# A change to a kernel

A Trainium2 kernel in Tile. Each change is traced through the code before it is run; then its result is given, and at the end why.

## The inputs

From the reference program:

~~~python
D_MODEL = 1024
BATCH = 1
SEQ = 512
DEPTH = 2
DEC_BATCH = 8
DEC_SEQ = 1
PAST_LEN = 2048
PAGE_SIZE = 128
N_A_LAYERS = DEPTH // 2
N_B_LAYERS = DEPTH - N_A_LAYERS
POOL_WINDOWS = (2, 4, 8, 16)
N_POOL_GROUPS = len(POOL_WINDOWS)
POOL_GROUP = D_MODEL // N_POOL_GROUPS
POOL_BUF = max(POOL_WINDOWS) - 1
HEAD_DIM = 64
N_HEADS = D_MODEL // HEAD_DIM
N_KV_HEADS = 4
GROUP = N_HEADS // N_KV_HEADS
KV_DIM = N_KV_HEADS * HEAD_DIM
WINDOW = 128
BLOCK = WINDOW
ROT_DIM = HEAD_DIM // 4
ROPE_THETA = 500000.0
D_FF = 2816
EPS = 1e-5
kernel_name = 'yoco_pool_swa_sink_macaron_step'
_drawn_inputs = setup_inputs
def setup_inputs(seed: int = 0) -> dict:
    key = jax.random.key(seed)
    ks = jax.random.split(key, 20)
    f32 = jnp.float32
    wb = min(WINDOW, PAST_LEN)
    nrm = lambda k, s, sc: jax.random.normal(k, s, f32) * sc
    return {
        'x_prompt': nrm(ks[0], (BATCH, SEQ, D_MODEL), 1.0),
        'x_sample': nrm(ks[1], (DEC_BATCH, DEC_SEQ, D_MODEL), 1.0),
        'state_pool': nrm(ks[2], (N_A_LAYERS, DEC_BATCH, POOL_BUF, D_MODEL), 1.0),
        'cache_k_win': nrm(ks[3], (DEC_BATCH, wb, N_KV_HEADS, HEAD_DIM), 1.0),
        'cache_v_win': nrm(ks[4], (DEC_BATCH, wb, N_KV_HEADS, HEAD_DIM), 1.0),
        'norm_g': 1.0 + nrm(ks[5], (DEPTH, 3, D_MODEL), 0.05),
        'ffn_w_gate': nrm(ks[6], (DEPTH, 2, D_MODEL, D_FF), D_MODEL ** -0.5),
        'ffn_w_up': nrm(ks[7], (DEPTH, 2, D_MODEL, D_FF), D_MODEL ** -0.5),
        'ffn_w_down': nrm(ks[8], (DEPTH, 2, D_FF, D_MODEL), D_FF ** -0.5),
        'pool_w': nrm(ks[9], (N_A_LAYERS, N_POOL_GROUPS, POOL_GROUP, POOL_GROUP), POOL_GROUP ** -0.5),
        'pool_scale': 1.0 + nrm(ks[10], (N_A_LAYERS, D_MODEL), 0.1),
        'kv_norm_g': 1.0 + nrm(ks[11], (D_MODEL,), 0.05),
        'w_kv': nrm(ks[12], (D_MODEL, 2 * KV_DIM), D_MODEL ** -0.5),
        'w_q': nrm(ks[13], (N_B_LAYERS, D_MODEL, N_HEADS * HEAD_DIM), D_MODEL ** -0.5),
        'w_o': nrm(ks[14], (N_B_LAYERS, N_HEADS * HEAD_DIM, D_MODEL), (N_HEADS * HEAD_DIM) ** -0.5),
        'attn_sinks': nrm(ks[15], (N_B_LAYERS, N_HEADS), 0.5),
        'final_norm_g': 1.0 + nrm(ks[16], (D_MODEL,), 0.05),
    }
def setup_inputs(seed=0):
    import zlib
    import numpy as np
    out = dict(_drawn_inputs(seed))
    spreads = {}
    factors = {'attn_sinks': 8.0}
    for name, (base, spread) in spreads.items():
        noise = np.random.default_rng([zlib.crc32(name.encode()), seed]).standard_normal(out[name].shape)
        drawn = base * np.exp(spread * noise) if base else spread * noise
        out[name] = __import__('jax').numpy.asarray(drawn.astype(out[name].dtype))
    for name, factor in factors.items():
        out[name] = (out[name] * factor).astype(out[name].dtype)
    return out
~~~

## The kernel

This version passes the check below. Parts that the changes do not touch are left out, as marked.

~~~python
import math
from contextlib import ExitStack
import numpy as np
import concourse.bass as bass
import concourse.tile as tile
from concourse import mybir
from concourse.masks import make_identity
from concourse._compat import with_exitstack
F32 = mybir.dt.float32
F32R = mybir.dt.float32r
I32 = mybir.dt.int32
AF = mybir.ActivationFunctionType
ALU = mybir.AluOpType
AX = mybir.AxisListType
P = 128
D = 1024
KT = 8
FF = 2816
SP = 512
NS = 8
TOK = SP + NS
TW = TOK + NS
H = TOK // 2
PARTS = (8, 8, 6)
LAG = 2
NPL = (2, 2, 2, 2)
HD = 64
NB = SP // P
WINS = (2, 4, 8, 16)
EPS = 1e-5
PAST = 2048
NEG = -1.0e30
C_MASK = 0
C_COS = C_MASK + 512
C_SIN = C_COS + TOK
C_SEL = C_SIN + TOK
C_AB = C_SEL + 32
C_END = C_AB + 2
B_G = 0
B_S = 512
B_T = 520
B_W = 776
def shape_constants():
    c = np.zeros((P, C_END), np.float32)
    q = np.arange(P)[:, None]
    j = np.arange(256)[None, :]
    ok = (j > q) & (j <= q + P)
    c[:, C_MASK : C_MASK + 256] = np.where(j <= q, 0.0, NEG)
    c[:, C_MASK + 256 : C_MASK + 512] = np.where(ok, 0.0, NEG)
    pos = np.concatenate([np.arange(SP), np.full(NS, PAST)]).astype(np.float32)
    inv = np.power(500000.0, -np.arange(8) * (2.0 / 16)).astype(np.float32)
    ang = (inv[:, None] * pos[None, :]).astype(np.float32).astype(np.float64)
    cos, sin = np.cos(ang), np.sin(ang)
    c[:, C_COS : C_COS + TOK] = 1.0
# ... lines 55 to 78 left out
def rows(raw):
    return raw.rearrange("p k c -> p (k c)").rearrange("p (r k c) -> p r k c", r=2, k=KT)
class Weights:
    def __init__(self, nc, rawp, splp, chunks_ahead, ahead):
        self.nc, self.rawp, self.splp = nc, rawp, splp
        self.ca, self.ahead = chunks_ahead, ahead
        self.chunks, self.items = [], []
        self.nl = self.na = self.ns = self.ng = 0
        self.late = None
    def chunk(self, *dmas):
        self.chunks.append([list(dmas), None, None])
        return len(self.chunks) - 1
    def piece(self, ch, view):
        self.items.append([ch, view, None])
    def last(self):
        if self.late is not None:
            self.piece(*self.late)
            self.late = None
    def load(self, i):
        while self.nl <= min(i, len(self.chunks) - 1):
            self.begin(len(self.chunks[self.nl][0]))
            self.nl += 1
    def begin(self, n):
        c = self.chunks[self.nl]
        if c[1] is None:
            c[1] = self.rawp.tile([P, KT, 256], F32, tag="raw", name=f"raw{self.nl}")
        for f in c[0][:n]:
            f(c[1])
        c[0] = c[0][n:]
    def add_up(self, i):
        while self.na <= min(i, len(self.chunks) - 1):
            c = self.chunks[self.na]
            if c[2]:
                c[2](c[1])
            self.na += 1
    def sums(self, ch, again):
        G, V, tmp = self.nc.gpsimd, self.nc.vector, {}
        def blk(raw, r, c):
            return rows(raw)[:, r - 1, 4 * c - 4 : 4 * c, :]
        def loaded(raw):
            s1 = self.splp.tile([P, 4, P], F32, tag="S", name="S", bufs=4)
            tmp[1] = s1
            again(s1)
            G.dma_start(s1, blk(raw, 2, 2), accum_op=ALU.add)
            G.dma_start(blk(raw, 2, 1), blk(raw, 1, 1), accum_op=ALU.add)
        self.chunks[ch][2] = loaded
        def s2(raw):
            V.tensor_tensor(blk(raw, 1, 1), blk(raw, 1, 1), tmp[1], op=ALU.add)
            return blk(raw, 1, 1)
        def s4(raw):
            V.tensor_tensor(blk(raw, 1, 2), blk(raw, 1, 2), blk(raw, 1, 1), op=ALU.add)
            return blk(raw, 1, 2)
        self.piece(ch, lambda raw: blk(raw, 1, 1))
        self.piece(ch, lambda raw: tmp[1])
        self.last()
        self.piece(ch, s2)
        self.piece(ch, lambda raw: blk(raw, 1, 2))
        self.piece(ch, s4)
        self.piece(ch, lambda raw: blk(raw, 2, 1))
        self.late = (ch, lambda raw: blk(raw, 2, 2))
    def _split(self, i):
        nc = self.nc
        while self.ns <= min(i, len(self.items) - 1):
# ... lines 142 to 146 left out
            wh = self.splp.tile([P, 4, P], F32R, tag="wh", name="wh")
            wl = self.splp.tile([P, 4, P], F32R, tag="wl", name="wl")
# ... lines 149 to 159 left out
    def get(self):
        self._split(self.ng)
        w = self.items[self.ng][2]
        self.ng += 1
        return w
    def prefetch(self):
        self._split(self.ng - 1 + self.ahead)
@with_exitstack
def yoco_step(ctx, tc, ins, outs):
# ... lines 169 to 172 left out
    V, S, T = nc.vector, nc.scalar, nc.tensor
    cp = ctx.enter_context(tc.tile_pool(name="cp", bufs=1))
    big = ctx.enter_context(tc.tile_pool(name="big", bufs=8))
    rawp = ctx.enter_context(tc.tile_pool(name="rawp", bufs=3))
    splp = ctx.enter_context(tc.tile_pool(name="splp", bufs=6))
    psp = ctx.enter_context(tc.tile_pool(name="psp", bufs=4, space=bass.MemoryType.PSUM))
    cnt = [0]
    def duo():
        cnt[0] += 1
        return psp.tile([P, 2, 512], F32, tag="ps", name=f"ps{cnt[0]}")
    def ps():
        return duo()[:, 0, :]
    def pair(tags, shape, dtype=F32R):
        return tuple(big.tile(shape, dtype, tag=t, name=t) for t in tags)
    XX, TT, HH = ("xh", "xl"), ("th", "tl"), ("hh", "hl")
    def split(dst, src, scale=None):
        hi, lo = dst
        if scale is None:
            S.activation(hi, src, AF.Copy)
            V.tensor_tensor(lo, src, hi.bitcast(F32), op=ALU.subtract)
        else:
            S.activation(hi, src, AF.Copy, scale=scale)
            V.scalar_tensor_tensor(lo, src, scale, hi.bitcast(F32), op0=ALU.mult, op1=ALU.subtract)
    def later(ins):
        return tc.keep_in_program_order(ins)
    W = Weights(nc, rawp, splp, 2, 5)
    def ld(dst, src):
        return lambda raw: later(nc.sync.dma_start(dst(raw), src))
    def plain(ch, kt, col):
        n = (kt + 1) // 2
        for k0, k1 in ((0, n), (n, kt)):
            W.piece(ch, lambda raw, k0=k0, k1=k1: raw[:, k0:k1, col : col + P])
            W.last()
# ... lines 206 to 275 left out
    ident = cp.tile([P, P], F32, name="ident")
    make_identity(nc, ident)
    ones = cp.tile([P, P], F32, name="ones")
    V.memset(ones, 1.0)
    acc = cp.tile([P, TW], F32, name="acc")
    V.memset(acc[:, TOK:], 0.0)
    x = [cp.tile([P, TOK], F32, name=f"x{k}") for k in range(KT)]
    gT = cp.tile([P, 72], F32, name="gT")
    def gcol(n, k):
        return gT[:, n * 8 + k : n * 8 + k + 1]
    N_KV, N_FIN, N_PS = 6, 7, 8
    r_tok = cp.tile([P, 8], F32, name="r_tok")
    R = cp.tile([P, TOK], F32, name="R")
    def hcols(t, hf):
        return t[:, hf * H : (hf + 1) * H]
    def halves(t):
        return t.rearrange("p (h c) -> p h c", h=2)
    def square(k, pool, tag, order=lambda ins: ins):
        sq = pool.tile([P, TOK], F32, tag=tag, name="sq", bufs=1 if tag == "rp0" else 2)
        S.activation(sq, x[k], AF.Square)
        if k == 0:
            order(V.tensor_copy(acc[:, :TOK], sq))
        else:
            order(V.tensor_tensor(acc[:, :TOK], acc[:, :TOK], sq, op=ALU.add))
    pss_ = [None]
    nsb = [4]
    def rstd_tok():
        pss_[0] = duo()
        pss = pss_[0][:, 0, :]
        for t in range(5):
            lo = t * P if t < 4 else 400
            T.matmul(pss[:, t : t + 1], acc[:, lo : lo + P], ones[:, 0:1], start=True, stop=True)
        v = cp.tile([P, 5], F32, tag="nv", name="nv")
        y = cp.tile([P, 5], F32, tag="ny", name="ny")
        t1 = cp.tile([P, 5], F32, tag="nt", name="nt")
        V.tensor_scalar(v, pss[:, :5], 1.0 / D, EPS, op0=ALU.mult, op1=ALU.add)
        V.tensor_scalar(y.bitcast(I32), v.bitcast(I32), 1, None, op0=ALU.arith_shift_right)
        V.tensor_scalar(y.bitcast(I32), y.bitcast(I32), -1.0, float(0x5F3759DF), op0=ALU.mult, op1=ALU.add)
        for it in range(3):
            V.tensor_tensor(t1, y, y, op=ALU.mult)
            V.scalar_tensor_tensor(t1, t1, -0.5, v, op0=ALU.mult, op1=ALU.mult)
            o = r_tok[:, :5] if it == 2 else y
            V.scalar_tensor_tensor(o, t1, 1.5, y, op0=ALU.add, op1=ALU.mult)
    def rstd_all(pool):
        dg2 = pool.tile([P, NS], F32, tag="dg2", name="dg2", bufs=1)
        pr, pr2 = pss_[0][:, 1, :], pss_[0][:, 0, 8 : 8 + NS]
        for t in range(4):
            dg = pool.tile([P, P], F32, tag="dg", name="dg", bufs=4)
            V.tensor_scalar(dg, ident, r_tok[:, t : t + 1], None, op0=ALU.mult)
            T.matmul(pr[:, t * P : (t + 1) * P], ones, dg, start=True, stop=True)
        V.tensor_scalar(dg2, ident[:, 112:120], r_tok[:, 4:5], None, op0=ALU.mult)
        T.matmul(pr2, ones, dg2, start=True, stop=True)
        S.copy(R[:, :SP], pr)
        S.copy(R[:, SP:], pr2)
    def terms(w, xx):
        return ((w[0], xx[0]), (w[0], xx[1]), (w[1], xx[0]))
    def mm(w, kk, mov, banks, first, last, halves=(0, 1)):
        for i, (a, b) in enumerate(terms(w, mov)):
            for hf in halves:
                T.matmul(
                    banks[:, hf, :H],
                    a[:, kk, :],
                    hcols(b, hf),
                    start=(first and i == 0),
                    stop=(last and i == 2),
                )
    def mm_tile(mov, banks, prefetch=True):
        nk = len(mov)
        n = (nk + 1) // 2
        for k0, k1 in ((0, n), (n, nk)):
            w = W.get()
            if prefetch:
                W.prefetch()
            for k in range(k0, k1):
                mm(w, k - k0, mov[k], banks, k == 0, k == nk - 1)
    def product(mov, bank, more=False):
        w = W.get()
        W.prefetch()
        for kk in range(4):
            for i, (a, b) in enumerate(terms(w, mov[kk])):
                T.matmul(
                    bank[:, :H],
                    a[:, kk, :],
                    b,
                    start=(not more and kk == 0 and i == 0),
                    stop=(kk == 3 and i == 2),
                    skip_group_check=more,
                )
    def hidden(g, hs):
        hp = pair(hs.tags, [P, TOK])
        split(hp, g)
        hs.append(hp)
    class Hidden(list):
        def __init__(self, tags):
            self.tags = tags
    def plain_tile(tmp, mov, hs, hooks):
        pg, pu = duo(), duo()
        for k0 in (0, 4):
            for banks in (pg, pu):
                w = W.get()
                W.prefetch()
                for k in range(k0, k0 + 4):
                    mm(w, k - k0, mov[k], banks, k == 0, k == KT - 1)
                if hooks:
                    hooks.pop(0)()
        g = tmp.tile([P, TOK], F32, tag="g", name="g")
        t = tmp.tile([P, TOK], F32, tag="t", name="t")
        V.tensor_tensor(halves(g), pg[:, :, :H], halves(R), op=ALU.mult)
        S.activation(t, g, AF.Silu)
        V.scalar_tensor_tensor(halves(g), pu[:, :, :H], -1.0, halves(t), op0=ALU.mult, op1=ALU.mult)
        hidden(g, hs)
    unfinished = []
    def finish():
        if unfinished:
            unfinished.pop()()
    def strassen_tile(tmp, xx, tt, hs):
        B = lambda src, ks, hf: [tuple(hcols(z, hf) for z in src[k]) for k in ks]
        lo, up = range(4), range(4, 8)
        g = tmp.tile([P, TOK], F32, tag="g", name="g")
        t = tmp.tile([P, TOK], F32, tag="t", name="t")
        sa = tmp.tile([P, TOK], F32, tag="sa", name="sa")
        sb = tmp.tile([P, H], F32, tag="sb", name="sb", bufs=nsb[0])
        a, c = duo()[:, 0, :], duo()
        product(B(xx, lo, 0), a)
        S.copy(hcols(sa, 0), a[:, :H])
        product(B(tt, lo, 0), c[:, 1, :])
        S.copy(sb, c[:, 1, :H])
        finish()
        product(B(tt, lo, 1), a, True)
        S.copy(hcols(sa, 1), a[:, :H])
        product(B(xx, up, 0), c[:, 0, :])
        product(B(xx, up, 1), c[:, 1, :], True)
        V.tensor_tensor(halves(g), halves(sa), c[:, :, :H], op=ALU.add)
        V.tensor_tensor(g, g, R, op=ALU.mult)
        S.activation(t, g, AF.Silu)
        product(B(tt, up, 0), a, True)
        V.tensor_tensor(sb, sb, a[:, :H], op=ALU.add)
        def rest():
            V.tensor_tensor(hcols(g, 1), sb, hcols(t, 1), op=ALU.mult)
            product(B(tt, up, 1), a, True)
            V.tensor_tensor(hcols(g, 0), a[:, :H], hcols(t, 0), op=ALU.mult)
            hidden(g, hs)
        unfinished.append(rest)
    def sums(tmp, n, tt):
        for k in range(4):
            xa = tmp.tile([P, TOK], F32, tag="sa", name="xa")
            xb = tmp.tile([P, TOK], F32, tag="sa", name="xb")
            for kk, xn in ((k, xa), (k + 4, xb)):
                S.activation(xn, x[kk], AF.Copy, scale=gcol(n, kk))
            t12 = tmp.tile([P, TOK], F32, tag="sb", name="t12", bufs=nsb[0])
            t34 = tmp.tile([P, TOK], F32, tag="sb", name="t34", bufs=nsb[0])
            b11, b12, b21, b22 = hcols(xa, 0), hcols(xa, 1), hcols(xb, 0), hcols(xb, 1)
            t1, t2, t3, t4 = hcols(t12, 0), hcols(t12, 1), hcols(t34, 0), hcols(t34, 1)
            V.tensor_tensor(t1, b11, b12, op=ALU.subtract)
            V.scalar_tensor_tensor(t2, t1, -1.0, b22, op0=ALU.mult, op1=ALU.subtract)
            tt[k] = pair(TT, [P, TOK])
            split(tt[k], t12)
            yield
            V.tensor_tensor(t3, b22, b12, op=ALU.subtract)
            V.scalar_tensor_tensor(t4, t2, -1.0, b21, op0=ALU.mult, op1=ALU.subtract)
            tt[k + 4] = pair(TT, [P, TOK])
            split(tt[k + 4], t34)
            yield
    def ffn(fi, tmp, mov, hooks, tt, tags, after, before_last=None):
        j = 0
        for pi, n in enumerate(PARTS):
            last = pi == len(PARTS) - 1
            hs = Hidden(tags)
            for _ in range(n):
                if j < NPL[fi]:
                    plain_tile(tmp, mov, hs, hooks)
                else:
                    while hooks:
                        hooks.pop(0)()
                    strassen_tile(tmp, mov, tt, hs)
                j += 1
            nk = (n + 1) // 2
            for m0 in range(0, KT, 2):
                banks = {m: duo() for m in (m0, m0 + 1)}
                if m0 == 0:
                    late = []
                    for m in (0, 1):
                        for k0, k1 in ((0, nk), (nk, n)):
                            w = W.get()
                            for k in range(k0, min(k1, n - 1)):
                                mm(w, k - k0, hs[k], banks[m], k == 0, False)
                            finish()
                        late.append((w, m))
                    for w, m in late:
                        mm(w, n - 1 - nk, hs[n - 1], banks[m], False, True)
                    W.prefetch()
                for m in (m0, m0 + 1):
                    if m0:
                        mm_tile(hs, banks[m])
                    u = tmp.tile([P, TOK], F32, tag="sb", name="u", bufs=nsb[0])
                    V.tensor_tensor(halves(u), banks[m][:, :, :H], halves(R), op=ALU.mult)
                    V.scalar_tensor_tensor(x[m], u, -0.5, x[m], op0=ALU.mult, op1=ALU.add)
                    if last:
                        if before_last is not None:
                            next(before_last, None)
                        after(m)
    def ff_pool():
        return tc.tile_pool(name="ff", bufs=2)
    def deferred(n, tmp, tag, tags, lst, w=TOK):
        def f(k):
            z = pair(tags, [P, w])
            split(tuple(a[:, :TOK] for a in z), x[k], gcol(n, k))
            lst.append(z)
            square(k, tmp, tag)
        return f
    def start_hooks(tmp, n, tt):
        steps = sums(tmp, n, tt)
        step = lambda: next(steps, None)
        return [step, rstd_tok, lambda: rstd_all(tmp)] + [step] * 8
    mov1 = []
    with ff_pool() as tmp:
        grow = tmp.tile([72, P], F32, tag="g", name="grow")
        nc.scalar.dma_start(grow[0:48, :], norm_g.rearrange("l n (k p) -> (l n k) p", p=P))
        xs = [big.tile([NS, 512], F32, tag=t, name="xs") for t in HH]
        for i in range(2):
            nc.scalar.dma_start(xs[i], x_sample[:, 0, i * 512 : (i + 1) * 512])
        nc.scalar.dma_start(grow[48:56, :], kv_norm_g.rearrange("(k p) -> k p", p=P))
        nc.scalar.dma_start(grow[56:64, :], final_norm_g.rearrange("(k p) -> k p", p=P))
        nc.scalar.dma_start(grow[64:72, :], pool_scale.rearrange("l (k p) -> (l k) p", p=P))
        sinks = cp.tile([P, 64], F32, name="sinks")
        nsinks = cp.tile([P, 64], F32, name="nsinks")
        sink_s = cp.tile([P, 2], F32, name="sink_s")
        sraw = cp.tile([P, 16], F32, name="sraw")
        xv = x_prompt[0].rearrange("(b p) c -> p b c", p=P)
        xt = {}
        for c in range(4):
            for b2 in range(2):
                xt[c, b2] = big.tile([P, 2, 256], F32, tag=TT[b2], name="xt")
                eng = nc.scalar if b2 and c < 2 else nc.sync
                later(eng.dma_start(xt[c, b2], xv[:, 2 * b2 : 2 * b2 + 2, c * 256 : (c + 1) * 256]))
            if c in (0, 2):
                W.begin(2)
        W.load(2)
        mov0, tt = [], {}
        for k in range(KT):
            if k == 0:
                pg = duo()
                T.transpose(pg[:, 0, :72], grow, ident[:72, :72])
                S.copy(gT, pg[:, 0, :72])
                px = pg[:, 1, :]
                for i in range(KT):
                    o = px[:, i * NS : (i + 1) * NS]
                    T.transpose(o, xs[i // 4][:, (i % 4) * P : (i % 4 + 1) * P], ident[:NS, :NS])
            pk = ps()
            for b in range(NB):
# ... lines 526 to 538 left out
        sel = cp.tile([P, 34], F32, name="sel")
        sts = cp.tile([P, KT, NS], F32, name="sts")
        def pool_prep():
            wp3 = pool_w[0].rearrange("g (k p) c -> p (g k) c", p=P)
            def raw(shape, src):
                r = splp.tile(shape, F32, tag="S", name="pr", bufs=4)
                nc.scalar.dma_start(r, src)
                return r
            st = [raw([120, 512], state_pool[0, :, :, i * 512 : (i + 1) * 512].rearrange("b r c -> (b r) c")) for i in (0, 1)]
            nc.scalar.dma_start(sel, consts[:, C_SEL : C_SEL + 34])
            pst = ps()
            for k in range(KT):
                T.matmul(
                    pst[:, k * NS : (k + 1) * NS],
                    st[k // 4][:, (k % 4) * P : (k % 4 + 1) * P],
                    sel[:120, (k // 2) * NS : (k // 2 + 1) * NS],
                    start=True,
                    stop=True,
                )
            V.tensor_copy(sts, pst[:, : KT * NS].rearrange("p (k s) -> p k s", k=KT))
            yield
            raws = []
            for i in range(4):
                raws.append(raw([P, 2, 256], wp3[:, 2 * i : 2 * i + 2, :]))
            for i in range(4):
                prep["w", i] = pair(TT, [P, 2, 256])
                split(prep["w", i], raws[i])
                raws.append(raw([P, 512], bands[:, i, :512]))
                yield
            for i in range(4):
                G = big.tile([P, B_T], F32R, tag="th", name="G")
                S.activation(G[:, :512], raws[4 + i], AF.Copy)
                prep["G", i] = G
                raws.append(raw([P, B_W - 512], bands[:, i, 512:]))
            yield
            for i in range(4):
                S.activation(prep["G", i][:, 512:], raws[8 + i][:, : B_T - 512], AF.Copy)
                bt = big.tile([P, 2, 256], F32R, tag="tl", name="bt")
                split((bt[:, 0, :], bt[:, 1, :]), raws[8 + i][:, B_T - 512 :])
                prep["T", i] = bt
                if i % 2:
                    yield
        ffn(0, tmp, mov0, start_hooks(tmp, 0, tt), tt, HH, deferred(1, tmp, "g", XX, mov1, TW), pool_prep())
    with tc.tile_pool(name="pm", bufs=2) as pm:
        for k in range(KT):
            split(tuple(z[:, TOK:TW] for z in mov1[k]), sts[:, k, :])
        tok0 = (0, 128, 256, 384, 400)
        r5 = pm.tile([P, 1], F32, name="r5", bufs=1)
        def zt(gi):
            pd = duo()
            banks = [pd[:, 0, :], pd[:, 1, :], ps()]
            wh, wl = prep["w", gi]
            views = []
            for tau in range(5):
                o = banks[tau // 2][:, (tau % 2) * 256 : (tau % 2) * 256 + 256]
                views.append(o)
                n = 0
                for kk in range(2):
                    xh, xl = mov1[2 * gi + kk]
                    s = slice(tok0[tau], tok0[tau] + P)
                    for a, b in ((xh, wh), (xh, wl), (xl, wh)):
                        T.matmul(o, a[:, s], b[:, kk, :], start=(n == 0), stop=(n == 5))
                        n += 1
            return views
        def zt_evac(views):
            zh = pm.tile([P, 5, 256], F32R, tag="zh", name="zh")
            zl = pm.tile([P, 5, 256], F32R, tag="zl", name="zl")
            for tau in range(5):
                split((zh[:, tau, :], zl[:, tau, :]), views[tau], r_tok[:, tau : tau + 1] if tau < 4 else r5)
            return zh, zl
        def band(gi, zz):
            zh, zl = zz
            Gt, (th, tl) = prep["G", gi], (prep["T", gi][:, 0, :], prep["T", gi][:, 1, :])
            G = lambda c: Gt[:, B_G + c : B_G + c + 256]
# ... lines 613 to 640 left out
        mov2 = []
        hx = pm.tile([P, KT, P], F32, name="hx", bufs=1)
# ... lines 643 to 646 left out
        z1 = zt(1)
        V.tensor_scalar(r5, r_tok[:, 4:5], sel[:, 32:33], sel[:, 33:34], op0=ALU.mult, op1=ALU.add)
        e0 = zt_evac(z0)
        z2 = zt(2)
# ... lines 651 to 658 left out
        for m in range(KT):
            square(m, pm, "sq", later)
        for a in range(2):
            pt = ps()
            for k in range(4):
                T.transpose(pt[:120, k * P : (k + 1) * P], hx[:, a * 4 + k, 0:120], ident)
            hrow = splp.tile([120, 512], F32, tag="S", name="hrow", bufs=4)
            S.activation(hrow, pt[:120, :], AF.Copy, scale=r_tok[:120, 4:5])
            cols = slice(a * 512, (a + 1) * 512)
            nc.gpsimd.dma_start(pool_prompt[0, 0, :, cols], hrow[97:112, :])
            nc.gpsimd.dma_start(pool_sample[0, :, 14, cols], hrow[112:120, :])
    movk = []
    with ff_pool() as tmp:
        later(nc.sync.dma_start(pool_sample[0, :, 0:14, :], state_pool[0, :, 1:15, :]))
        for dst, src in ((k_win_s, cache_k), (v_win_s, cache_v)):
            later(
                nc.sync.dma_start(
                    dst[:, 0:127].rearrange("b s g d -> b s (g d)"), src[:, 1:128].rearrange("b s g d -> b s (g d)")
                )
            )
        later(nc.sync.dma_start(sraw, attn_sinks.broadcast_to([P, 16])))
        for b in range(NS):
            later(nc.sync.dma_start(sink_s[b * 16 : (b + 1) * 16, 0:1], attn_sinks.rearrange("l h -> h l")))
        tt = {}
        ffn(1, tmp, mov2, start_hooks(tmp, 2, tt), tt, HH, deferred(N_KV, tmp, "g", XX, movk))
    kvs = ExitStack()
    kvp = kvs.enter_context(tc.tile_pool(name="kvp", bufs=1))
    kT = [kvp.tile([P, TOK], F32, tag="kT", name=f"kT{g}", bufs=2) for g in range(2)]
    vtok = kvp.tile([P, NB, 256], F32, name="vtok")
    knew = kvp.tile([NS, 256], F32, name="knew")
    vnew = kvp.tile([NS, 256], F32, name="vnew")
    swap = [i + 8 if i < 8 else i - 8 if i < 16 else i for i in range(32)]
    def rope(out, banks, cosr, sinr, pool, tags):
        n = 1 if tags[0] == "rp0" else 2
        raw = pool.tile([P, TOK], F32, tag=tags[0], name="rp0", bufs=n)
        sw = pool.tile([P, TOK], F32, tag=tags[1], name="rp1", bufs=n)
        S.copy(halves(raw), banks[:, :, :H])
        V.tensor_tensor(halves(out), banks[:, :, :H], halves(cosr), op=ALU.mult)
        V.stream_shuffle(sw, raw, swap)
        V.tensor_tensor(sw, sw, sinr, op=ALU.mult)
        V.tensor_tensor(out, out, sw, op=ALU.add)
    mov4 = []
    nsb[0] = 3
    with ff_pool() as tmp:
        s4 = sinks.rearrange("p (g i b e) -> p g i b e", g=2, i=4, b=4)
        sr = sraw.rearrange("p (g e i) -> p g i e", g=2, e=2)
        for b in range(4):
            for g in range(2):
                V.tensor_copy(s4[:, g, :, b, :], sr[:, g])
        V.tensor_scalar(nsinks, sinks, -1.0, None, op0=ALU.mult)
        V.tensor_scalar(sink_s[:, 1:2], sink_s[:, 0:1], -1.0, None, op0=ALU.mult)
        cs = rawp.tile([P, 2, TOK], F32, tag="raw", name="cs")
        nc.scalar.dma_start(cs.rearrange("p a t -> p (a t)"), consts[:, C_COS : C_COS + 2 * TOK])
        def kv_pass(after):
            banks = [duo() for _ in range(2)]
            for k0 in (0, 4):
                ws = [W.get(), W.get()]
                W.prefetch()
                for k in range(k0, k0 + 4):
                    for w, bk in zip(ws, banks):
                        mm(w, k - k0, movk[k], bk, k == 0, k == KT - 1)
                    after(k)
            return banks
        def during_k(k):
            if k == 1:
                rstd_tok()
            if k == 3:
                rstd_all(tmp)
        mov3, tt = [], {}
        steps = sums(tmp, 3, tt)
        def during_v(k):
            mov3.append(pair(HH, [P, TOK]))
            split(mov3[k], x[k], gcol(3, k))
            if k >= 4:
                next(steps)
        kb = kv_pass(during_k)
        for i in range(2):
# ... lines 736 to 739 left out
        vT = [tmp.tile([P, TOK], F32, tag="g", name="vT") for g in range(2)]
        for g in range(2):
            V.tensor_tensor(halves(vT[g]), vb[g][:, :, :H], halves(R), op=ALU.mult)
        def outputs():
            win = tmp.tile([P, 256], F32, tag="t", name="win")
            pk = ps()
            for g in range(2):
                T.transpose(pk[:, g * P : (g + 1) * P], kT[g][:, 384:512], ident)
                T.transpose(pk[:NS, 256 + g * P : 256 + (g + 1) * P], kT[g][:, SP:], ident)
            S.copy(win, pk[:, :256])
            S.copy(knew, pk[:NS, 256:512])
            nc.gpsimd.dma_start(k_win_p[0].rearrange("s g d -> s (g d)"), win)
            nc.gpsimd.dma_start(k_win_s[:, 127].rearrange("b g d -> b (g d)"), knew)
            for b2 in range(2):
                pv = ps()
                for b in (2 * b2, 2 * b2 + 1):
                    for g in range(2):
                        o = (b % 2) * 256 + g * P
                        T.transpose(pv[:, o : o + P], vT[g][:, b * P : (b + 1) * P], ident)
                S.copy(vtok[:, 2 * b2 : 2 * b2 + 2, :], pv.rearrange("p (b c) -> p b c", b=2))
            nc.gpsimd.dma_start(v_win_p[0].rearrange("s g d -> s (g d)"), vtok[:, 3, :])
            pvs = ps()
            for g in range(2):
                T.transpose(pvs[:NS, g * P : (g + 1) * P], vT[g][:, SP:], ident)
            S.copy(vnew, pvs[:NS, :256])
            nc.gpsimd.dma_start(v_win_s[:, 127].rearrange("b g d -> b (g d)"), vnew)
        step = lambda: next(steps, None)
        hooks = [step, outputs] + [step] * 4
        ffn(2, tmp, mov3, hooks, tt, XX, deferred(4, tmp, "g", HH, mov4))
    nsb[0] = 4
    mov5, mov6 = [], []
    with tc.tile_pool(name="at", bufs=2) as at:
        cst = at.tile([P, 512], F32, name="cst", bufs=1)
        nc.scalar.dma_start(cst, consts[:, C_MASK : C_MASK + 512])
        cosq, sinq = pair(XX, [P, TOK], F32)
        nc.scalar.dma_start(cosq, consts[:, C_COS : C_COS + TOK])
        nc.scalar.dma_start(sinq, consts[:, C_SIN : C_SIN + TOK])
        kc = rawp.tile([P, NS, 256], F32, tag="raw", name="kc")
        vc = [splp.tile([P, 2, 256], F32, tag="S", name="vc", bufs=4) for _ in range(4)]
# ... lines 779 to 783 left out
        qz = at.tile([P, 2, 2, 4, NS], F32, name="qz", bufs=1)
        nc.gpsimd.memset(qz, 0.0)
        oS = at.tile([P, KT, NS], F32, name="oS", bufs=1)
        oT = [big.tile([P, SP], F32, tag="th", name="oT") for t in range(KT)]
        kk, vv = [], []
        for g in range(2):
            kk.append(pair(("tl", "tl"), [P, SP]))
            split(kk[g], kT[g][:, :SP])
        for b2 in range(2):
            vv.append(pair(("tl", "tl"), [P, 2, 256]))
            split(vv[b2], vtok[:, 2 * b2 : 2 * b2 + 2, :])
        def q_half(banks, k0):
            w = W.get()
            W.prefetch()
            for k in range(k0, k0 + 4):
                mm(w, k - k0, mov4[k], banks, k == 0, k == KT - 1)
        def q_evac(t, banks):
            qT = at.tile([P, TOK], F32, tag="qT", name="qT", bufs=1)
            rope(qT, banks, cosq, sinq, at, ("rp0", "rp1"))
            qq = pair(XX, [P, SP])
            split(qq, qT[:, :SP])
            for e in range(2):
                rows = slice(e * 64, e * 64 + 64)
                V.tensor_copy(qz[rows, t // 4, e, t % 4, :], qT[rows, SP:])
            return qq
        class Unit:
            def __init__(self, t, h):
                self.t, self.h = t, h
                self.bs = (2 * h, 2 * h + 1)
# ... lines 813 to 827 left out
            def softmax(self):
                c0 = self.t * 8 + self.h * 4
                mx, nm, es, den = (at.tile([P, 4], F32, tag=n, name=n) for n in ("mx", "nm", "es", "den"))
                self.sms = []
                for bi, b in enumerate(self.bs):
                    if (2 * self.t + self.h) % 3 < 2:
                        sm = at.tile([P, 512], F32, tag="sm", name="sm", bufs=4)
                    else:
                        sm = kvp.tile([P, TOK], F32, tag="kT", name="sm", bufs=2)
# ... lines 837 to 862 left out
            def turn(self):
                self.pts = []
                both = duo()
                for bi, b in enumerate(self.bs):
                    kts = (0,) if b == 0 else (0, 1)
                    pt = both[:, bi, :]
                    for kt in kts:
                        for e in range(2):
                            T.transpose(
                                pt[:, kt * 256 + e * P : kt * 256 + (e + 1) * P],
                                self.sms[bi][:, e * 256 + kt * P : e * 256 + (kt + 1) * P],
                                ident,
                            )
                    n = len(kts) * 256
                    pp = pair(XX, [P, 512])
                    split(tuple(z[:, :n] for z in pp), pt[:, :n])
                    self.pts.append(pp)
            def values(self):
                gp = self.t // 4
                po = ps()
                for bi, b in enumerate(self.bs):
                    kts = (0,) if b == 0 else (0, 1)
                    pth, ptl = self.pts[bi]
                    n = 0
                    for kt in kts:
# ... lines 888 to 891 left out
                        for a, p_ in ((vh, pth), (vl, pth), (vh, ptl)):
                            T.matmul(
# ... lines 894 to 896 left out
                                start=(n == 0),
                                stop=(n == 3 * len(kts) - 1),
                            )
                            n += 1
                po3 = po.rearrange("p (b e q) -> p b e q", b=2, e=2)
                for e in range(2):
                    rows = slice(e * 64, e * 64 + 64)
                    dst = oT[self.t][rows, self.bs[0] * P : (self.bs[1] + 1) * P].rearrange("p (b q) -> p b q", b=2)
                    S.copy(dst, po3[rows, :, e, :])
        qb, qq = {}, {}
        def q_part(t, h):
            if h == 0:
                qb[t] = duo()
            q_half(qb[t], 4 * h)
        for h in (0, 1):
            q_part(0, h)
        rstd_tok()
        q_part(1, 0)
        rstd_all(at)
        q_part(1, 1)
        for tab in (cosq, sinq):
            V.scalar_tensor_tensor(tab, tab, 0.125, R, op0=ALU.mult, op1=ALU.mult)
        for h in (0, 1):
            q_part(2, h)
        qq[0] = q_evac(0, qb[0])
        q_parts = {1: [(3, 0), (3, 1)]}
        q_evacs = {0: 1, 1: 2, 2: 3}
        for t in range(4, KT):
            q_parts[2 * t - 6], q_parts[2 * t - 5] = [(t, 0)], [(t, 1)]
            q_evacs[2 * t - 5] = t
        prT = at.tile([P, P], F32, name="prT", bufs=1)
        def turn_keys(b):
            pk = ps()
            for g in range(2):
                T.transpose(pk[:, g * P : (g + 1) * P], kc[:, b, g * P : (g + 1) * P], ident)
            S.copy(kc[:, b, :], pk[:, :256])
        def sample_scores(pd, bs):
            for b in bs:
                for g in range(2):
                    c0 = b * 16 + g * 8
                    T.matmul(
                        pd[:, 0, c0 : c0 + 8],
                        kc[:, b, g * P : (g + 1) * P],
                        qz[:, g, :, :, b],
                        start=True,
                        stop=True,
                    )
        def sample_softmax(pd):
            sT = at.tile([P, P], F32, name="sT", bufs=1)
            V.tensor_copy(sT, pd[:, 0, :P])
            T.transpose(pd[:, 1, :P], sT, ident)
            smx = at.tile([P, 4], F32, name="smx", bufs=1)
            pr = at.tile([P, P], F32, name="pr", bufs=1)
# ... lines 950 to 956 left out
            return pr
        def sample_values(pd, pr, bs):
            if bs[0] == 0:
                T.transpose(pd[:, 0, :P], pr, ident)
# ... lines 961 to 979 left out
        def o_split():
            t = len(mov5)
            z = pair(HH, [P, TOK])
            split(tuple(a[:, :SP] for a in z), oT[t])
            mov5.append(z)
        def o_samples(t):
            split(tuple(a[:, SP:TOK] for a in mov5[t]), oS[:, t, :])
        parts = {}
        def o_part(m, k0, halves_=(0, 1), after=None):
            if m not in parts:
                parts[m] = duo(), W.get()
                W.prefetch()
            bank, w = parts[m]
            for k in range(k0, k0 + 4):
                mm(w, k - k0, mov5[k], bank, k == k0, k == k0 + 3, halves_)
            if halves_[-1] == 1:
                V.tensor_tensor(halves(x[m]), bank[:, :, :H], halves(x[m]), op=ALU.add)
                del parts[m]
                if after is not None:
                    after(m)
# ... lines 1000 to 1011 left out
        for n in range(2 * KT + LAG):
# ... lines 1013 to 1028 left out
            if n >= 11:
                while len(mov5) < (n - LAG + 1) // 2:
                    o_split()
                    if n > 13:
                        o_samples(len(mov5) - 1)
            if n == 13:
                for t in range(len(mov5)):
                    o_samples(t)
        after_o = deferred(5, at, "rp0", XX, mov6)
        for m in range(KT):
            o_part(m, 4, after=after_o)
    kvs.close()
    with ff_pool() as tmp:
        tt, yt = {}, {}
        def turn(k, xg):
            pd = duo()
            pa, pb = pd[:, 0, :], pd[:, 1, :]
            for t in range(4):
                T.transpose(pa[:, t * P : (t + 1) * P], xg[:, t * P : (t + 1) * P], ident)
            T.transpose(pb[:120, :P], xg[:, 400:520], ident)
            for t in range(5):
                n = P if t < 4 else 120
                if k % 4 == 0:
                    yt[t, k // 4] = big.tile([P, 512], F32, tag=XX[k // 4], name="yt")
                dst = yt[t, k // 4][:n, (k % 4) * P : (k % 4 + 1) * P]
                src = pa[:, t * P : (t + 1) * P] if t < 4 else pb[:120, :P]
                if t % 2:
                    S.copy(dst, src)
                else:
                    V.tensor_copy(dst, src)
        waiting = []
        def final_after(k):
            square(k, tmp, "g")
            xg = tmp.tile([P, TOK], F32, tag="t", name="xg")
            S.activation(xg, x[k], AF.Copy, scale=gcol(N_FIN, k))
            if waiting:
                turn(*waiting.pop())
            waiting.append((k, xg))
        ffn(3, tmp, mov6, start_hooks(tmp, 5, tt), tt, HH, final_after)
        turn(*waiting.pop())
        rstd_tok()
        for t in range(5):
            n = P if t < 4 else 120
            for a in range(2):
                y = yt[t, a][:n, :]
                if a:
                    S.activation(y, y, AF.Copy, scale=r_tok[:n, t : t + 1])
                else:
                    V.tensor_scalar(y, y, r_tok[:n, t : t + 1], None, op0=ALU.mult)
                cols = slice(a * 512, (a + 1) * 512)
                eng = nc.sync if a else nc.scalar
                if t < 4:
                    eng.dma_start(y_prompt[0, t * P : (t + 1) * P, cols], y)
                else:
                    eng.dma_start(y_sample[:, 0, cols], yt[t, a][112:120, :])
_INS = ['x_prompt', 'x_sample', 'state_pool', 'cache_k_win', 'cache_v_win', 'norm_g', 'ffn_w_gate', 'ffn_w_up',
        'ffn_w_down', 'pool_w', 'pool_scale', 'kv_norm_g', 'w_kv', 'w_q', 'w_o', 'attn_sinks', 'final_norm_g']
_OUTS = [((1, 512, 1024), 'float32'), ((8, 1, 1024), 'float32'), ((1, 1, 15, 1024), 'float32'),
         ((1, 8, 15, 1024), 'float32'), ((1, 128, 4, 64), 'float32'), ((1, 128, 4, 64), 'float32'),
         ((8, 128, 4, 64), 'float32'), ((8, 128, 4, 64), 'float32')]
def kernel(**inputs):
    import concourse.bacc as _bacc
    import concourse.tile as _tile
    from concourse.bass_utils import run_bass_kernel_spmd as _run
    nc = _bacc.Bacc("TRN2", target_bir_lowering=False, num_devices=1)
    arrays, args = {}, []
    c, band = shape_constants()
    given = {name: np.ascontiguousarray(inputs[name]) for name in _INS}
    given["consts"], given["bands"] = c, band
    for name, a in given.items():
        arrays[f"in_{name}_dram"] = a
        args.append(nc.dram_tensor(f"in_{name}_dram", a.shape, mybir.dt.from_np(a.dtype), kind="ExternalInput").ap())
    outs = []
    for i, (shape, dtype) in enumerate(_OUTS):
        dt = mybir.dt.from_np(np.dtype(dtype))
        outs.append(nc.dram_tensor(f"out_{i}_dram", shape, dt, kind="ExternalOutput").ap())
# ... lines 1105 to 1109 left out
~~~

## The check

Each version is built for the chip and then run in the instruction-level simulator with its race detector on. The run must end, and the outputs must be finite and agree with the reference within bounds. A version can fail by a data race, a semaphore race, a deadlock, NaN or inf, wrong values, a read of memory that it has not written, or a refusal by the build. The simulator fills memory that was never written with NaN and refuses most reads of bytes that still belong to an earlier tile. Tile gives a tile its slot at its first write; tiles of one tag take their slots in the order in which the code first writes them, while other ready work may be reordered; a deadlock over slots is found when the kernel is built. The race detector takes semaphore waits and drains, with what follows from them, as order. Queue order serves between TensorE's matmuls and transposes, except in the row-tile case below; on another engine it does not order a compute instruction's write after an earlier compute instruction's read, whatever the distance. It also counts as data races, when nothing orders them, two engines on one PSUM bank and 32-partition quadrant, reads included; two matmuls from different row tiles of one tiling mode into one bank and quadrant; and two Pool instructions in which different Q7 cores both read or both write the same 16 partitions, the cores being counted from each operand's start partition. A wait on an engine's compute instruction covers its earlier compute instructions. Most reads of SBUF or PSUM bytes last written under another tensor's name are refused, padding included.

## Change 1, to the kernel above

~~~diff
--- before.py
+++ after.py
@@ -23,7 +23,7 @@
 H = TOK // 2
 PARTS = (8, 8, 6)
 LAG = 2
-NPL = (2, 2, 2, 2)
+NPL = (3, 2, 2, 2)
 HD = 64
 NB = SP // P
 WINS = (2, 4, 8, 16)
@@ -308,7 +308,7 @@
         v = cp.tile([P, 5], F32, tag="nv", name="nv")
         y = cp.tile([P, 5], F32, tag="ny", name="ny")
         t1 = cp.tile([P, 5], F32, tag="nt", name="nt")
-        V.tensor_scalar(v, pss[:, :5], 1.0 / D, EPS, op0=ALU.mult, op1=ALU.add)
+        later(V.tensor_scalar(v, pss[:, :5], 1.0 / D, EPS, op0=ALU.mult, op1=ALU.add))
         V.tensor_scalar(y.bitcast(I32), v.bitcast(I32), 1, None, op0=ALU.arith_shift_right)
         V.tensor_scalar(y.bitcast(I32), y.bitcast(I32), -1.0, float(0x5F3759DF), op0=ALU.mult, op1=ALU.add)
         for it in range(3):
@@ -316,15 +316,13 @@
             V.scalar_tensor_tensor(t1, t1, -0.5, v, op0=ALU.mult, op1=ALU.mult)
             o = r_tok[:, :5] if it == 2 else y
             V.scalar_tensor_tensor(o, t1, 1.5, y, op0=ALU.add, op1=ALU.mult)
-    def rstd_all(pool):
-        dg2 = pool.tile([P, NS], F32, tag="dg2", name="dg2", bufs=1)
+    def rstd_all():
         pr, pr2 = pss_[0][:, 1, :], pss_[0][:, 0, 8 : 8 + NS]
         for t in range(4):
-            dg = pool.tile([P, P], F32, tag="dg", name="dg", bufs=4)
-            V.tensor_scalar(dg, ident, r_tok[:, t : t + 1], None, op0=ALU.mult)
-            T.matmul(pr[:, t * P : (t + 1) * P], ones, dg, start=True, stop=True)
-        V.tensor_scalar(dg2, ident[:, 112:120], r_tok[:, 4:5], None, op0=ALU.mult)
-        T.matmul(pr2, ones, dg2, start=True, stop=True)
+            T.matmul(
+                pr[:, t * P : (t + 1) * P], r_tok[:, t : t + 1].broadcast_to([P, P]), ident, start=True, stop=True
+            )
+        T.matmul(pr2, r_tok[:, 4:5].broadcast_to([P, P]), ident[:, 112:120], start=True, stop=True)
         S.copy(R[:, :SP], pr)
         S.copy(R[:, SP:], pr2)
     def terms(w, xx):
@@ -368,7 +366,7 @@
     class Hidden(list):
         def __init__(self, tags):
             self.tags = tags
-    def plain_tile(tmp, mov, hs, hooks):
+    def plain_tile(tmp, mov, hs, hooks, early):
         pg, pu = duo(), duo()
         for k0 in (0, 4):
             for banks in (pg, pu):
@@ -380,9 +378,16 @@
                     hooks.pop(0)()
         g = tmp.tile([P, TOK], F32, tag="g", name="g")
         t = tmp.tile([P, TOK], F32, tag="t", name="t")
-        V.tensor_tensor(halves(g), pg[:, :, :H], halves(R), op=ALU.mult)
-        S.activation(t, g, AF.Silu)
-        V.scalar_tensor_tensor(halves(g), pu[:, :, :H], -1.0, halves(t), op0=ALU.mult, op1=ALU.mult)
+        if early:
+            S.copy(halves(g), pg[:, :, :H])
+            S.copy(halves(t), pu[:, :, :H])
+            V.tensor_tensor(g, g, R, op=ALU.mult)
+            S.activation(g, g, AF.Silu)
+            V.scalar_tensor_tensor(g, t, -1.0, g, op0=ALU.mult, op1=ALU.mult)
+        else:
+            V.tensor_tensor(halves(g), pg[:, :, :H], halves(R), op=ALU.mult)
+            S.activation(t, g, AF.Silu)
+            V.scalar_tensor_tensor(halves(g), pu[:, :, :H], -1.0, halves(t), op0=ALU.mult, op1=ALU.mult)
         hidden(g, hs)
     unfinished = []
     def finish():
@@ -426,24 +431,24 @@
             t34 = tmp.tile([P, TOK], F32, tag="sb", name="t34", bufs=nsb[0])
             b11, b12, b21, b22 = hcols(xa, 0), hcols(xa, 1), hcols(xb, 0), hcols(xb, 1)
             t1, t2, t3, t4 = hcols(t12, 0), hcols(t12, 1), hcols(t34, 0), hcols(t34, 1)
-            V.tensor_tensor(t1, b11, b12, op=ALU.subtract)
+            later(V.tensor_tensor(t1, b11, b12, op=ALU.subtract))
             V.scalar_tensor_tensor(t2, t1, -1.0, b22, op0=ALU.mult, op1=ALU.subtract)
             tt[k] = pair(TT, [P, TOK])
             split(tt[k], t12)
             yield
-            V.tensor_tensor(t3, b22, b12, op=ALU.subtract)
+            later(V.tensor_tensor(t3, b22, b12, op=ALU.subtract))
             V.scalar_tensor_tensor(t4, t2, -1.0, b21, op0=ALU.mult, op1=ALU.subtract)
             tt[k + 4] = pair(TT, [P, TOK])
             split(tt[k + 4], t34)
             yield
-    def ffn(fi, tmp, mov, hooks, tt, tags, after, before_last=None):
+    def ffn(fi, tmp, mov, hooks, tt, tags, after, before_last=None, early=True):
         j = 0
         for pi, n in enumerate(PARTS):
             last = pi == len(PARTS) - 1
             hs = Hidden(tags)
             for _ in range(n):
                 if j < NPL[fi]:
-                    plain_tile(tmp, mov, hs, hooks)
+                    plain_tile(tmp, mov, hs, hooks, early and j < 2)
                 else:
                     while hooks:
                         hooks.pop(0)()
@@ -483,10 +488,14 @@
             lst.append(z)
             square(k, tmp, tag)
         return f
-    def start_hooks(tmp, n, tt):
+    def start_hooks(tmp, n, tt, late):
         steps = sums(tmp, n, tt)
         step = lambda: next(steps, None)
-        return [step, rstd_tok, lambda: rstd_all(tmp)] + [step] * 8
+        none = lambda: None
+        def norm():
+            rstd_tok()
+            step()
+        return [none] * late + [norm, none, rstd_all] + [step] * 7
     mov1 = []
     with ff_pool() as tmp:
         grow = tmp.tile([72, P], F32, tag="g", name="grow")
@@ -578,7 +587,7 @@
                 prep["T", i] = bt
                 if i % 2:
                     yield
-        ffn(0, tmp, mov0, start_hooks(tmp, 0, tt), tt, HH, deferred(1, tmp, "g", XX, mov1, TW), pool_prep())
+        ffn(0, tmp, mov0, start_hooks(tmp, 0, tt, 2), tt, HH, deferred(1, tmp, "g", XX, mov1, TW), pool_prep())
     with tc.tile_pool(name="pm", bufs=2) as pm:
         for k in range(KT):
             split(tuple(z[:, TOK:TW] for z in mov1[k]), sts[:, k, :])
@@ -680,7 +689,7 @@
         for b in range(NS):
             later(nc.sync.dma_start(sink_s[b * 16 : (b + 1) * 16, 0:1], attn_sinks.rearrange("l h -> h l")))
         tt = {}
-        ffn(1, tmp, mov2, start_hooks(tmp, 2, tt), tt, HH, deferred(N_KV, tmp, "g", XX, movk))
+        ffn(1, tmp, mov2, start_hooks(tmp, 2, tt, 2), tt, HH, deferred(N_KV, tmp, "g", XX, movk))
     kvs = ExitStack()
     kvp = kvs.enter_context(tc.tile_pool(name="kvp", bufs=1))
     kT = [kvp.tile([P, TOK], F32, tag="kT", name=f"kT{g}", bufs=2) for g in range(2)]
@@ -693,7 +702,7 @@
         raw = pool.tile([P, TOK], F32, tag=tags[0], name="rp0", bufs=n)
         sw = pool.tile([P, TOK], F32, tag=tags[1], name="rp1", bufs=n)
         S.copy(halves(raw), banks[:, :, :H])
-        V.tensor_tensor(halves(out), banks[:, :, :H], halves(cosr), op=ALU.mult)
+        V.tensor_tensor(out, raw, cosr, op=ALU.mult)
         V.stream_shuffle(sw, raw, swap)
         V.tensor_tensor(sw, sw, sinr, op=ALU.mult)
         V.tensor_tensor(out, out, sw, op=ALU.add)
@@ -723,7 +732,7 @@
             if k == 1:
                 rstd_tok()
             if k == 3:
-                rstd_all(tmp)
+                rstd_all()
         mov3, tt = [], {}
         steps = sums(tmp, 3, tt)
         def during_v(k):
@@ -765,7 +774,7 @@
             nc.gpsimd.dma_start(v_win_s[:, 127].rearrange("b g d -> b (g d)"), vnew)
         step = lambda: next(steps, None)
         hooks = [step, outputs] + [step] * 4
-        ffn(2, tmp, mov3, hooks, tt, XX, deferred(4, tmp, "g", HH, mov4))
+        ffn(2, tmp, mov3, hooks, tt, XX, deferred(4, tmp, "g", HH, mov4), early=False)
     nsb[0] = 4
     mov5, mov6 = [], []
     with tc.tile_pool(name="at", bufs=2) as at:
@@ -912,7 +921,7 @@
             q_part(0, h)
         rstd_tok()
         q_part(1, 0)
-        rstd_all(at)
+        rstd_all()
         q_part(1, 1)
         for tab in (cosq, sinq):
             V.scalar_tensor_tensor(tab, tab, 0.125, R, op0=ALU.mult, op1=ALU.mult)
@@ -1064,7 +1073,7 @@
             if waiting:
                 turn(*waiting.pop())
             waiting.append((k, xg))
-        ffn(3, tmp, mov6, start_hooks(tmp, 5, tt), tt, HH, final_after)
+        ffn(3, tmp, mov6, start_hooks(tmp, 5, tt, 1), tt, HH, final_after)
         turn(*waiting.pop())
         rstd_tok()
         for t in range(5):
~~~

### Trace

1. The hunks, in the order of the diff.
 - `NPL`: FFN 0 gets three plain tiles instead of two.
 - `rstd_tok`: its first Vector instruction, the read of `pss`, is wrapped in `later`.
 - `rstd_all`: the tiles `dg` and `dg2` go. The stationary operand becomes a broadcast column of `r_tok` and the moving operand becomes `ident`. Outputs are still `pr` (second bank of the duo), `pr2` (first bank, columns 8 to 15), then `R`.
 - `plain_tile`: a flag `early` adds an evacuation through two Scalar copies into `g` and `t`, followed by a multiply with `R`.
 - `sums`: two subtractions are wrapped in `later`.
 - `ffn`: passes `early and j < 2`.
 - `start_hooks`: a new list with `late` leading empty hooks.
 - FFN 0 and FFN 1 pass 2, FFN 3 passes 1, FFN 2 passes `early=False`.
 - `rope`: the cosine multiply reads `raw` in SBUF instead of `banks`.
 - Two other callers of `rstd_all` lose an argument.

2. `NPL` and the weights. Each plain tile calls `W.get()` four times, over `k0` in (0, 4) and `banks` in (pg, pu). The items that a third plain tile consumes must be queued by the weight plan. plan_ffn is left out, so whether it follows `NPL[fi]` cannot be read. Part 0 of `PARTS` has 8 tiles, so the three plain tiles all lie in part 0.

3. The new matmuls in `rstd_all`. The product is `lhsT.T @ rhs`, as the Trainium skill's TensorE page states. With lhsT[k, m] = r_tok[k, t] for every m, and rhs the identity, out[m, n] = r_tok[n, t]. The old form, ones times diag(r_tok), gives the same value on every row.
 For the samples, `rstd_tok` at t = 4 starts at token 400, so rows 112 to 119 are tokens 512 to 519. `ident[:, 112:120]` picks those rows, giving out[m, n] = r_tok[112 + n, 4] over 8 columns. The shape of `pr2` is [128, 8], which agrees. Both operands are F32 in SBUF, start at partition 0 and step one row in dim 0; the zero step lies in the free dimension. Values and shapes agree.

4. Does `pr2` disturb the sums in the same bank? The columns `pss[:, 0:5]` are read by the `v` instruction inside `rstd_tok`, which precedes `rstd_all` in the code. `start=True` clears bits, not data, and columns 8 to 15 are disjoint from 0 to 4. Tile orders the Vector read against the TensorE write within that tile. Nothing is lost there.

5. The hook list. In `plain_tile` the lines `if hooks:` and `hooks.pop(0)()` sit inside `for banks in (pg, pu)`, within `for k0 in (0, 4)`. Each plain tile therefore pops up to four hooks, as long as the list lasts.
 For `late = 2` the list is: 0 none, 1 none, 2 norm, 3 none, 4 rstd_all, 5 to 11 step, which is 12 entries. `sums` yields eight times, and one step in `norm` plus seven gives eight, so `tt` is complete.
 In FFN 0, three plain tiles pop 12. In FFN 1, two tiles pop 8 and `while hooks` pops the remaining four before the first Strassen tile. The count of the `sums` steps is right.

6. Question: is `R` written before tile 0 reads it? In FFN 0, tile j = 0 pops entries 0, 1, 2 and 3. Entry 2 runs `rstd_tok`, which writes `r_tok` and not `R`; entry 3 is empty. Entry 4, `rstd_all`, is the first pop of tile j = 1.
 After its own loop tile 0 goes on at once, with `early` true, to `S.copy(halves(g), pg[:, :, :H])`, `S.copy(halves(t), pu[:, :, :H])` and `V.tensor_tensor(g, g, R, op=ALU.mult)`. So that instruction is traced before any `S.copy(R[:, :SP], pr)`.

7. Could Tile turn the order round? Dependencies come from the traced access history. A read traced before the write is an earlier reader, so the later `S.copy` into `R` must wait for it. The read does not wait for the copy. `early` lets the PSUM banks go without `R`, but the multiply itself stays in front of the write.

8. Is there an earlier writer of `R`? `R = cp.tile([P, TOK], F32, name="R")` is only an allocation with no memset printed beside it, although `acc` and `ones` do get one. The printed writes to `R` are the two copies in `rstd_all`. Before FFN 0 no printed line calls `rstd_all`. The gaps before it (among them lines 206 to 275, which precede the allocation, and 526 to 538, which begin inside the loop that transposes the input) cannot be read. The old kernel needed no earlier writer: its list `[step, rstd_tok, rstd_all]` wrote `R` at the third pop of tile 0. So the read in tile 0 finds a tile without a first write, on 520 columns by 128 partitions.

9. The same count for the other FFNs. FFN 1 with `late = 2` also reads `R` in tile 0 before its own `rstd_all`; there `R` still holds FFN 0's factors, which would give wrong values. FFN 3 with `late = 1` has rstd_all at entry 3, the fourth pop of tile 0, so `R` is ready. FFN 2 uses its own hooks and `R` from `during_k`. FFN 0's tile 1 and tile 2 come after entry 4 and read the written `R`.

10. PSUM slots. At tile 1 of FFN 0, `pg`, `pu` of tile 0, the norm's duo and the new `pg` fill the four; the new `pu` needs one of their slots, such as that of the old `pg`, freed by a Scalar copy that depends only on matmuls. No cycle arises through these slots.

11. `rope`: `raw` is written by `S.copy(halves(raw), banks[:, :, :H])` just before, over all 520 columns, and `out`, `raw` and `cosr` are [P, TOK] in SBUF from partition 0. The mult drops one PSUM reader only. The `later` wraps constrain order to that of the code, in which `rstd_tok` comes before the first `sums` step.

12. Weighing. The read of `R` in tile 0 of FFN 0 precedes every printed write, on every schedule, and comes before FFN 1's stale factors. It should be met first as a read of never-written memory; if it were let through, the NaN fill would spread through `g`. The other new operands hold up. The forecast is a failure by an unwritten read.

Verdict before the run: it reads memory that it has not written, or goes out of bounds (chance of passing: 4 in 100).

### Result

The version read memory that it had not written, or went out of bounds.

~~~text
RuntimeError: Attempt to read data for sbuf tensor R_89 (id: 19) accessed memory that's uninitialized
~~~

## Trying a fix

Steps 6 and 8 found this: `R_89` is the tile `R`, read by tile 0 of FFN 0 before `rstd_all`, entry 4 under `late = 2`. The argument must be 1, making it entry 3. FFN 1 repeats the slip with stale factors (step 9) and is mended too.

~~~diff
--- before.py
+++ after.py
@@ -588,5 +588,5 @@
                 if i % 2:
                     yield
-        ffn(0, tmp, mov0, start_hooks(tmp, 0, tt, 2), tt, HH, deferred(1, tmp, "g", XX, mov1, TW), pool_prep())
+        ffn(0, tmp, mov0, start_hooks(tmp, 0, tt, 1), tt, HH, deferred(1, tmp, "g", XX, mov1, TW), pool_prep())
     with tc.tile_pool(name="pm", bufs=2) as pm:
         for k in range(KT):
@@ -690,5 +690,5 @@
             later(nc.sync.dma_start(sink_s[b * 16 : (b + 1) * 16, 0:1], attn_sinks.rearrange("l h -> h l")))
         tt = {}
-        ffn(1, tmp, mov2, start_hooks(tmp, 2, tt, 2), tt, HH, deferred(N_KV, tmp, "g", XX, movk))
+        ffn(1, tmp, mov2, start_hooks(tmp, 2, tt, 1), tt, HH, deferred(N_KV, tmp, "g", XX, movk))
     kvs = ExitStack()
     kvp = kvs.enter_context(tc.tile_pool(name="kvp", bufs=1))
~~~

With `late` at 1, `rstd_all` is the fourth pop of tile 0, so both copies into `R` precede its multiply in the code. The list has 11 entries and still eight `sums` steps, finished before Strassen. `rstd_tok` returns to the old kernel's second pop, needing three of four PSUM slots. The remaining risk is a fault hidden so far, in the left-out weight plan for three plain tiles or in the broadcast operand. A pass is likely. Chance of passing: 87 in 100.

The patched version passed the check.

The pass confirms that `late` at 1 puts `rstd_all` ahead of tile 0's multiply, and clears the risks of the weight plan and the broadcast operand for the check; it does not test the FFN 1 edit alone, and the patched version was not run on a chip. The patch cures the fault. The argument need not be exactly 1, as the try says: at 0 `rstd_all` would be the third pop of tile 0, also ahead of the multiply (not run). The patch gives up one hook of delay and, in tile 0, evacuation traced ahead of `rstd_all`. No other printed place needs mending.

## Why change 1 failed

The deciding rule comes from the check: a Vector multiply's read of bytes never written is refused. Tile orders a later write after an earlier read, so it cannot supply the missing value. Before the change `rstd_all` was the third of tile 0's four pops, ahead of the multiply.

A chip would be harmed: by the code, tile 0 would multiply by whatever those bytes held, and in FFN 1 by FFN 0's factors (not run).

The trace in hindsight. Step 6 decided it, and step 7 shut out reordering; both hold. The recounts hold too: 12 entries for `late` 2, eight steps for eight yields, and the fourth pop in FFN 3. Step 2 left the weight plan open, as plan_ffn is not printed; step 8 left gaps before the read. The result shows that no line in those gaps wrote all the bytes read; the patched version, which keeps three plain tiles, settles the weight plan for the check. Step 9's stale `R` in FFN 1 was not reached; the patched version lacks it, since `late` is 1 there too.

To carry over. When a change delays the hook that writes a shared tile, count the pops per loop trip and compare the trip of the write with the first trip that reads it. Evacuating the PSUM banks early does not move a multiply that still reads that tile.
